# A change to a kernel

A Trainium2 kernel in raw Bass. Each change is traced through the code before it is run; then its result is given, and at the end why.

## The inputs

From the reference program:

~~~python
D_MODEL = 1024
BATCH = 1
SEQ = 256
DEPTH = 2
MEM_LEN = 256
N_BRANCHES = 4
MIX_WIDTH = D_MODEL // N_BRANCHES
HEAD_DIM = 64
MIX_HEADS = MIX_WIDTH // HEAD_DIM
NSA_CMP_LEN = 32
NSA_CMP_STRIDE = 16
NSA_SLC_LEN = 64
NSA_TOP_N = 8
NSA_WINDOW = 512
Q_BLOCK = 128
FORCE_BONUS = 1e4
N_BUCKETS = 32
MAX_DISTANCE = 128
RET_CHUNK = 128
ROPE_BASE = 10000.0
RET_NORM_EPS = 1e-5
RWKV_DECAY_LORA = 32
RWKV_AAA_LORA = 32
RWKV_GATE_LORA = 64
RWKV_GN_EPS = 64e-5
RWKV_SIZES = (MIX_WIDTH, MIX_WIDTH, MIX_WIDTH, RWKV_DECAY_LORA, RWKV_AAA_LORA, RWKV_GATE_LORA)
RWKV_COLS = sum(RWKV_SIZES)
CONV_WIDTH = 3
XA_HEADS = 4
XA_HEAD_DIM = D_MODEL // XA_HEADS
D_FF = 4 * D_MODEL
IN_SIZES = (MIX_WIDTH, 6 * HEAD_DIM, 3 * MIX_HEADS, 4 * MIX_WIDTH, RWKV_COLS, 3 * MIX_WIDTH, N_BRANCHES * D_MODEL)
IN_COLS = sum(IN_SIZES)
RMS_EPS = 1e-6
NEG_INF = -1e30
N_EVEN = (DEPTH + 1) // 2
N_ODD = DEPTH // 2
EPS = 1e-6
LRU_WIDTH = D_MODEL // 2
LRU_BLOCKS = 8
CONV_W = 4
LRU_C = 8.0
def setup_inputs(seed=0):
    out = dict(first_inputs(seed))
    for name, value in second_inputs(seed + 1).items():
        if name != "x":
            out[name + "_2"] = value
    return out
def setup_inputs(seed=0):
    import zlib
    import numpy as np
    out = dict(_drawn_inputs(seed))
    spreads = {}
    factors = {'nsa_cmp_pe': 5.785,
     'ret_norm_g': 5.321,
     'rwkv_w2': 3.366,
     'rwkv_a0': 2.883,
     'rwkv_k_k': 5.744,
     'rwkv_k_a': 4.569,
     'rwkv_ln_g': 5.78,
     'rwkv_ln_b': 6.197,
     'ln_xa_pre': 2.961,
     'ln_xa_post': 2.781,
     'ln_mlp_pre': 3.108,
     'ln_mlp_post': 3.304,
     'norm_mix_2': 6.098,
     'norm_ffn_2': 5.494,
     'norm_final_2': 8.184,
     'ev_conv_b_2': 6.596,
     'ev_ga_w_2': 3.684,
     'ev_ga_b_2': 27.174,
     'ev_gx_b_2': 8.0,
     'ev_f_b_2': 62.812,
     'od_gate_b_2': 8.0,
     'od_head_norm_2': 25.347}
    for name, (base, spread) in spreads.items():
        noise = np.random.default_rng([zlib.crc32(name.encode()), seed]).standard_normal(out[name].shape)
        drawn = base * np.exp(spread * noise) if base else spread * noise
        out[name] = jnp.asarray(drawn.astype(out[name].dtype))
    for name, factor in factors.items():
        out[name] = (out[name] * factor).astype(out[name].dtype)
    return out
~~~

## The kernel

This version passes the check below. Parts that the changes do not touch are left out, as marked.

~~~python
import math
from contextlib import ExitStack
import numpy as np
import concourse.bass as bass
from concourse import mybir
F32 = mybir.dt.float32
U32 = mybir.dt.uint32
I32 = mybir.dt.int32
ALU = mybir.AluOpType
ACT = mybir.ActivationFunctionType
AX = mybir.AxisListType.X
P = 128
D = 1024
T = 256
NT = T // P
KD = D // P
DEPTH = 2
HD = 64
H = 4
MW = H * HD
CH = 64
NC = T // CH
# ... lines 23 to 31 stand in the diff
NEXP = 8
BIG, SMALL = 128, 64
PAIRS = NEXP // 2
STEP = 256
UPS = FFE // STEP
LEVELS = [2, 4, 8, 16, 32, 64]
# ... lines 38 to 41 left out
    half = NBUCKET // 2
# ... lines 43 to 49 left out
PARAMS = dict([(n, DEPTH * KD) for n in GAINS] + [("peT", DEPTH * CMP_LEN), ("muT", DEPTH * 7)] + [(n, DEPTH * 2) for n in VECS]
              + [("convw", DEPTH * 6), ("convw2", 16)] + [(n, 4) for n in VEC2]
              + [("fb", 1), ("routw", KD * NEXP), ("gw2", 512), ("w2s", DEPTH * MW), ("a2s", DEPTH * MW), ("g2s", DEPTH * MW),
                 ("retg", DEPTH * MW), ("lng", DEPTH * MW), ("lnb", DEPTH * MW)])
PARAM_AT = dict(zip(PARAMS, np.cumsum([0] + list(PARAMS.values())).tolist()))
PARAM_W = sum(PARAMS.values())
GAIN_W = len(GAINS) * DEPTH * KD
def slabs_of(n):
    return [(c, min(c + 512, n)) for c in range(0, n, 512)]
IN_SLABS = ([(0, KS0), (KS0, RET0), (RET0, RET0 + 512), (RET0 + 512, RWKV0), (CONV0, CONV0 + 512), (CONV0 + 512, GATE0),
# ... lines 60 to 63 left out
def start_of(slabs, c0):
    return sum((c1 - b0) * D for b0, c1 in slabs[:[b for b, _ in slabs].index(c0)])
def tiled(w, slabs):
    return np.concatenate([w[:, c0:c1].reshape(KD, P, c1 - c0).transpose(1, 0, 2).ravel() for c0, c1 in slabs])
def stepped(w):
    return np.ascontiguousarray(w.reshape(KD, P, -1, STEP).transpose(2, 1, 0, 3)).reshape(-1, P, KD * STEP)
def in_twos(w):
# ... lines 71 to 77 stand in the diff
    return np.concatenate([lora, k, r, v], axis=1)
def by_parity(w, axis):
    shape = w.shape
    w = w.reshape(shape[:axis] + (2, 2, HD) + shape[axis + 1:])
    return np.ascontiguousarray(np.swapaxes(w, axis, axis + 1)).reshape(shape)
def laid_out(inputs):
    f = {n: np.asarray(v) for n, v in inputs.items()}
    o = {"x": f["x"], "mem": f["mem"]}
    o["w_in"] = np.stack([tiled(front(f["w_in"][l]), IN_SLABS) for l in range(DEPTH)])
    for n in ("w_mix_out", "xa_wq", "xa_wkv", "xa_wo", "ev_w_out_2", "od_w_out_2"):
        o[n] = np.stack([tiled(w, slabs_of(w.shape[1])) for w in f[n]])
# ... lines 89 to 95 stand in the diff
    o["mlp_w1"] = np.stack([in_twos(stepped(w)) for w in f["mlp_w1"]])
    o["ev_ffn_w13"] = np.concatenate([stepped(f["ev_ffn_w1_2"][0]), stepped(f["ev_ffn_w3_2"][0])], axis=2)
    o["od_exp_w13"] = np.stack([np.concatenate([stepped(f["od_exp_w1_2"][0][e]), stepped(f["od_exp_w3_2"][0][e])], axis=2) for e in range(NEXP)])
    for n in ("mlp_w2", "ev_ffn_w2_2", "od_exp_w2_2"):
        w = f[n] if n != "od_exp_w2_2" else f[n][0]
        o[n] = np.ascontiguousarray(w.reshape(w.shape[0], -1, 2, P, D).transpose(0, 1, 3, 2, 4)).reshape(w.shape[0], -1, P, 2 * D)
# ... lines 102 to 104 left out
    for n in GAINS:
        p[n] = f[n].reshape(DEPTH, KD, P).transpose(2, 0, 1)
    p["peT"] = f["nsa_cmp_pe"].transpose(2, 0, 1)
    p["muT"] = rwkv_order(f["rwkv_mu"]).reshape(DEPTH, 7, P).transpose(2, 0, 1)
    for n in VECS:
        p[n] = f[n].reshape(DEPTH, 2, P).transpose(2, 0, 1)
    p["convw"] = f["conv_w"].reshape(DEPTH, 3, 2, P).transpose(3, 0, 1, 2)
    p["convw2"] = f["ev_conv_w_2"][0].reshape(4, 4, P).transpose(2, 0, 1)
    for n in VEC2:
        p[n] = f[n][0].reshape(4, P).T
    p["fb"] = f["ev_f_b_2"].T
    p["routw"] = f["od_router_2"][0].reshape(KD, P, NEXP).transpose(1, 0, 2)
    p["gw2"] = f["od_gate_w2_2"][0]
    for n, src, row in (("w2s", "rwkv_w2", 0), ("a2s", "rwkv_a2", 32), ("g2s", "rwkv_g2", HD)):
        p[n] = np.zeros((P, DEPTH, MW), np.float32)
        p[n][row:row + f[src].shape[1]] = (by_parity(f[src], 2) if n == "g2s" else f[src]).transpose(1, 0, 2)
    for n, src in (("retg", f["ret_norm_g"]), ("lng", by_parity(f["rwkv_ln_g"], 1)), ("lnb", by_parity(f["rwkv_ln_b"], 1))):
        p[n] = np.broadcast_to(src, (P, DEPTH, MW))
    params = np.zeros((P, PARAM_W), np.float32)
    for n, v in p.items():
        params[0:v.shape[0], PARAM_AT[n]:PARAM_AT[n] + PARAMS[n]] = v.reshape(v.shape[0], -1)
# ... lines 126 to 131 left out
    o["bias"] = np.ascontiguousarray(table.reshape(NT, P, T, 2, 2).transpose(1, 0, 4, 3, 2)).reshape(P, -1)
# ... lines 133 to 138 left out
    o["lru_gate_w"] = gd.reshape(P, -1)
# ... lines 140 to 177 left out
        self.sem = ctx.enter_context(nc.semaphore(name))
# ... lines 179 to 185 left out
def build(nc, a, out):
# ... lines 187 to 193 left out
    def sem(name):
        return count_of(name).sem
    def value(s, count):
        return count if loop.reg is None else loop.reg * s.per_round + count
    def up(name, by=1):
        s = count_of(name)
        s.posted += by
        if loop.reg is not None:
            loop.touched[(s, "")] = s.per_round
        return by
    def at(name):
        return value(count_of(name), count_of(name).posted)
    def due(who, name, by=1):
        s = count_of(name)
        s.taken[who] = s.taken.get(who, 0) + by
        if loop.reg is not None:
            loop.touched[(s, who)] = s.per_round
        return value(s, s.taken[who])
# ... lines 212 to 229 left out
    with ctx:
# ... lines 231 to 241 left out
        work = sb("work", [P, 16 * UNIT])
        cst = sb("cst", [P, C_W])
        resets = sb("resets", [P, HC, CH])
        ps = ctx.enter_context(nc.psum_tensor("ps", [P, 8, 512], F32))
        stat = sb("stat", [P, 64])
        st2 = sb("st2", [P, 64])
        def U(n, units=1, off=0, size=None, parts=P):
            size = units * UNIT if size is None else size
            return work[0:parts, n * UNIT + off:n * UNIT + off + size]
        def banks(b, n=1, parts=P):
            return ps[0:parts, b:b + n, :].rearrange("p b c -> p (b c)")
        ident = cst[:, C_IDENT:C_IDENT + 128]
# ... lines 254 to 258 left out
        def param(name, pattern, parts=P, **sizes):
# ... lines 260 to 279 left out
        load, key, by_size, rank_f = (fbT[:, 6688 + 8 * i:6696 + 8 * i] for i in range(4))
# ... lines 281 to 322 left out
        def halves_of(n, half=0):
# ... lines 324 to 405 left out
        class Ring:
# ... lines 407 to 410 left out
            def load(self, sp, parts, end=None):
                n, b = self.loaded, self.loaded % len(self.bufs)
                self.loaded += 1
                self.ends.append(end or (self.used, 1))
                if n >= len(self.bufs):
                    name, by = self.ends[n - len(self.bufs)]
                    sp.wait_ge(sem(name), due("sp", name, by))
                full = f"{self.name}_full{b}"
                for dst, src in parts:
                    sp.dma_start(dst(self.bufs[b]), src).then_inc(sem(full), up(full, 16))
            def take(self, pe, parts=1):
                b = self.taken % len(self.bufs)
                self.taken += 1
                full = f"{self.name}_full{b}"
                pe.wait_ge(sem(full), due("pe", full, 16 * parts))
                return self.bufs[b]
        ringA, ringB = (Ring(n, [buf[:, i, :] for i in range(2)]) for n, buf in (("slabA", slabA), ("slabB", slabB)))
        up_rings = (Ring("up_a", [slabA[:, 0, :], slabA[:, 1, :]], "up_a"), Ring("up_b", [fbT[:, 0:4096]], "up_b"))
        down_rings = (Ring("down_a", [slabB[:, 0, :], slabB[:, 1, :]], "down_a"), Ring("down_b", [fbT[:, 4096:6144]], "down_b"))
        def block_of(w, start, width, parts=P):
            return bass.AP(tensor=w.tensor, offset=w.offset + start, ap=[[width, parts], [1, width]])
        def cols(w, slabs, c0):
            n = dict(slabs)[c0] - c0
            return (lambda s: s[:, 0:KD * n]), block_of(w, start_of(slabs, c0), KD * n)
# ... lines 435 to 443 left out
        def _(sp):
            def linear(w, n, ends, first=0):
                for c0, end in zip(range(first, n, 512), ends):
                    ringA.load(sp, [cols(w, slabs_of(n), c0)], end)
            def groups(n):
                return "proj_ready", n
            def whole(s):
                return s
            def ffn_steps(steps, gated, w13, w2, last=None):
                for n in range(steps + 1):
                    if n < steps and gated:
                        ringA.load(sp, [(whole, w13[n])], ("hidden_psum", 2) if n < plain_steps(gated) else ("up_products", 4))
                    elif n < steps and n % 2 == 0:
                        ringA.load(sp, [(whole, w13[n // 2])], ("hidden_psum", 4) if n < plain_steps(gated) else ("up_products", 4))
                    if n:
                        ringB.load(sp, [(whole, w2[n - 1])], last if n == steps else None)
            for t in range(NT):
                sp.dma_start(x[:, t, :], a["x"][0, t * P:(t + 1) * P, :]).then_inc(sem(f"x_loaded{t}"), up(f"x_loaded{t}", 16))
                if t == 0:
                    sp.dma_start(cst[:, 0:C_RMASK], a["consts"][:, 0:C_RMASK]).then_inc(sem("ident_loaded"), up("ident_loaded", 16))
# ... lines 464 to 472 stand in the diff
                    for half in range(2):
                        ringA.load(sp, [cols(w, IN_SLABS, GATE0 + m * D + half * 512)], groups(4) if (i, half) == (3, 0) else None)
                        if half == 0:
                            ringB.load(sp, [(whole, a["w_branch"][l, m])], ("side_psum", KD))
                rows = (None, ("rows_psum", 2))
                linear(a["w_mix_out"][l], D, rows)
                of_last_gates = 2
                for c0, n in ((0, of_last_gates + 2), (512, 4)):
                    ringA.load(sp, [cols(a["xa_wkv"][l], slabs_of(2 * D), c0)], groups(n))
                linear(a["xa_wq"][l], D, 2 * [groups(4)])
                linear(a["xa_wkv"][l], 2 * D, 2 * [groups(4)], first=D)
# ... lines 484 to 486 left out
            for (c0, _), n in zip(EVEN_SLABS, (1, 2, 2, 4, 4, 2)):
                ringA.load(sp, [cols(a["ev_w_in_2"], EVEN_SLABS, c0)], groups(n))
            linear(a["ev_w_out_2"][0], D, sums)
            ffn_steps(FF2 // STEP, True, a["ev_ffn_w13"], a["ev_ffn_w2_2"][0])
            for (c0, _), n in zip(ODD_SLABS, (1, 2, 2, 2, 2, 2, 2)):
                ringA.load(sp, [cols(a["od_w_in_2"], ODD_SLABS, c0)], groups(n))
            linear(a["od_w_out_2"][0], D, sums)
            sp.wait_ge(sem("experts_ranked"), due("sp", "experts_ranked"))
            of = {}
            def id_of(g, side):
                r = g // UPS + PAIRS * side
                if r not in of:
                    of[r] = sp.value_load(expert[:, r:r + 1], min_val=0, max_val=NEXP - 1)
                return of[r]
            def up_slab(g, side):
                if g < PAIRS * UPS:
                    up_rings[side].load(sp, [(whole, a["od_exp_w13"][bass.ds(id_of(g, side), 1), g % UPS, :, :].rearrange("e p n -> p (e n)"))])
            def down_slab(g, side):
                if g < PAIRS * UPS:
                    down_rings[side].load(sp, [(whole, a["od_exp_w2_2"][bass.ds(id_of(g, side), 1), g % UPS, :, :].rearrange("e p n -> p (e n)"))])
# ... lines 507 to 515 left out
            for t in (1, 0):
                sp.wait_ge(sem("result_rows"), due("sp", "result_rows"))
                sp.dma_start(out[0, t * P:(t + 1) * P, :], x[:, t, :]).then_inc(sem("result_out"), up("result_out", 16))
            sp.wait_ge(sem("result_out"), due("sp", "result_out", 32))
# ... lines 520 to 522 left out
        def _(pool):
            def row(ap1, parts):
                return bass.AP(tensor=ap1.tensor, offset=ap1.offset, ap=[[0, parts], [1, ap1.shape[0]]])
# ... lines 526 to 538 left out
            with nc.allow_non_contiguous_dma(reason="rows for every partition"):
# ... lines 540 to 556 left out
                pool.wait_ge(sem("nsa_done"), due("pool", "nsa_done", DEPTH))
# ... lines 558 to 562 left out
        def _(pe):
# ... lines 564 to 569 left out
            def group(pieces):
                g = proj["pe"]
                proj["pe"] += 1
                if proj["held"] == PROJ:
                    pe.wait_ge(sem("proj_free"), due("pe", "proj_free"))
                else:
                    proj["held"] += 1
                for lhs, rhs, rows, c0, n in pieces:
                    for k in range(KD):
                        last = mm(ps[0:rows, g % PROJ, c0:c0 + n], lhs(k), rhs(k), start=(k == 0), stop=(k == KD - 1))
                last.then_inc(sem("proj_ready"), up("proj_ready"))
# ... lines 581 to 588 left out
                    pe.wait_ge(sem("proj_free"), due("pe", "proj_free"))
# ... lines 590 to 608 left out
            def chT(slab, n, c0, width, dst=0):
                v = kview(slab, n)
                return (lambda k: v[:, k, c0:c0 + width]), (lambda k: hT[:, k, :]), width, dst, T
            def rowsof(slab, n, c0, width, t, dst=0, src=None):
                v, s = kview(slab, n), (hT if src is None else src)
                return (lambda k: s[:, k, t * P:(t + 1) * P]), (lambda k: v[:, k, c0:c0 + width]), P, dst, width
# ... lines 615 to 625 left out
            def split_groups(groups, then_T):
                first = proj["pe"]
                for g in range(first, first + len(groups)):
                    if proj["held"] == PROJ:
                        pe.wait_ge(sem("proj_free"), due("pe", "proj_free"))
                    else:
                        proj["held"] += 1
                proj["pe"] += len(groups)
                for t in range(NT):
# ... lines 635 to 637 left out
                    for g, pieces in enumerate(groups, first):
                        for p, (lhs, rhs, rows, c0, n) in enumerate(pieces):
                            for k in range(KD):
                                if g == first and p == 0 and k == KD // 2:
                                    take_hT(1)
                                last = mm(ps[0:rows, g % PROJ, c0 + t * P:c0 + (t + 1) * P], lhs(k), hT[:, k, t * P:(t + 1) * P], start=(k == 0), stop=(k == KD - 1))
# ... lines 644 to 654 left out
                last.then_inc(sem("weightsT_psum"), up("weightsT_psum"))
            def nsa(l):
                qT = U(2, size=512).rearrange("p (c t) -> p c t", c=2)
                kT = U(3, off=512, size=512).rearrange("p (b t) -> p b t", b=2)
                vr = U(4, size=256).rearrange("p (t c) -> p t c", t=NT)
                s = ringA.take(pe)
# ... lines 661 to 686 stand in the diff
                    n = NCMP if kind == 0 else (t + 1) * P
                    for h in range(H):
                        r = slice(HD * (h % 2), HD * (h % 2 + 1))
                        last = mm(ps[:, 4 + h % 2, h // 2 * n:(h // 2 + 1) * n],
                                  qT[r, h // 2, t * P:(t + 1) * P], kcT[r] if kind == 0 else kT[r, kind - 1, 0:n], start=True, stop=True)
                    last.then_inc(sem("scores"), up("scores"))
                nsa_scores(0)
                for i in range(3 * NT):
                    t, kind = i // 3, i % 3
                    next_inputs(i)
                    softmax_turn(NCMP if kind == 0 else (t + 1) * P)
# ... lines 698 to 701 left out
                    for h in range(H):
                        o = ps[HD * (h % 2):HD * (h % 2 + 1), 3, (h // 2) * T + t * P:(h // 2) * T + (t + 1) * P]
                        q = h % 2 * 2 + h // 2
                        if kind == 0:
                            last = mm(o, vc, PT[0:NCMP, q * P:(q + 1) * P], start=(t == 0 and h < 2), stop=False, skip_group_check=True)
                        else:
                            for s2 in range(t + 1):
                                last = mm(o, vr[:, s2, (kind - 1) * HD:kind * HD], PT[:, ((t + 1) * q + s2) * P:((t + 1) * q + s2 + 1) * P],
                                          start=False, stop=(kind == 2 and t == 1 and s2 == 1), skip_group_check=True)
                    last.then_inc(sem("attn_out"), up("attn_out"))
            def next_inputs(i):
                if i % 2 == 0:
                    side["slab"] = ringA.take(pe)
                s = side["slab"]
                if i < 4:
                    group([rowsof(s, 512, 0, 512, i % 2)])
                elif i < 6:
                    group([chT(s, 512, 256 * (i % 2) + P * j, P, T * j) for j in range(2)])
                else:
                    group([chT(s, 256, P * j, P, T * j) for j in range(2)])
            def rwkv_inputs(i):
                if i % 4 == 0:
                    side["slab"] = ringA.take(pe)
                n = 512 if i < 4 else CONV0 - RWKV0 - 512
                group([chT(side["slab"], n, P * (i % 4), P)])
# ... lines 727 to 898 left out
                pe.wait_ge(sem("proj_free"), due("pe", "proj_free", proj["held"]))
# ... lines 900 to 906 left out
                    pe.wait_ge(sem("proj_free"), due("pe", "proj_free"))
# ... lines 908 to 961 left out
                        pe.wait_ge(sem("proj_free"), due("pe", "proj_free"))
# ... lines 963 to 997 left out
                pe.wait_ge(sem("proj_free"), due("pe", "proj_free", proj["held"]))
# ... lines 999 to 1418 left out
            def turn_spread(parts):
                pe.wait_ge(sem("pick_gates"), due("pe", "pick_gates", len(parts) * NT))
# ... lines 1421 to 1515 left out
        def _(act):
            def A(o, i, f=ACT.Copy, **kw):
                nc.scalar.activation(o, i, f, **kw).then_inc(sem("act_order"), up("act_order"))
                act.wait_ge(sem("act_order"), at("act_order"))
            def take():
                act.wait_ge(sem("proj_ready"), due("act", "proj_ready"))
                b = proj["act"] % PROJ
                proj["act"] += 1
                return ps[:, b, :]
            def side_gates(n):
                for u in range(gated["act"], gated["act"] + n):
# ... lines 1527 to 1531 left out
                    nc.scalar.activation(half[:, T:2 * T], ps[:, side_bank(u), T:2 * T], ACT.Copy).then_inc(sem("side_gate"), up("side_gate"))
# ... lines 1533 to 1537 left out
            def paired_gates():
                while proj["act"] % PROJ != gate_pairs[0] % PROJ:
                    proj["act"] += 1
                for i, u in enumerate(gate_pairs):
                    for c in (slice(0, 4), slice(4, 7)):
                        nc.scalar.activation(gate_products(i)[:, c, :], take()[:, 0:(c.stop - c.start) * P].rearrange("p (c t) -> p c t", t=P), ACT.Copy).then_inc(sem("proj_free"), up("proj_free"))
                        act.wait_ge(sem("proj_free"), at("proj_free"))
# ... lines 1545 to 1549 left out
                    for j in range(2):
# ... lines 1551 to 1553 left out
                        nc.scalar.activation(half[:, T:2 * T], ps[:, b, j * T:(j + 1) * T], ACT.Copy).then_inc(sem(done), up(done))
                        act.wait_ge(sem(done), at(done))
                        nc.scalar.activation(half[:, 0:T], gate_joined(i)[:, 2 * j:2 * j + 2, :].rearrange("p q t -> p (q t)"), ACT.Sigmoid).then_inc(sem("side_gate"), up("side_gate"))
# ... lines 1557 to 1563 left out
            def two_heads(dst, h, p, scale=1.0, done=True):
                A(dst[:, h, :], p[0:HD, 0:T], scale=scale)
                nc.scalar.activation(dst[:, h + 1, :], p[HD:P, 0:T], ACT.Copy, scale=scale).then_inc(sem("proj_free"), up("proj_free"))
                act.wait_ge(sem("proj_free"), at("proj_free"))
            def load_root():
                A(stat[:, 60:61], stat[:, 60:61], ACT.Sqrt)
            def mean_square(rows, m):
                A(U(12), rows, ACT.Square, accum_out=m)
# ... lines 1572 to 1592 left out
            drained = list(range(DEPTH + 1))
            def ffn_products(steps, gated):
# ... lines 1595 to 1600 left out
                for i in range(plain_steps(gated), steps):
                    for w in range(1 + gated):
                        p = products_in(i, w, gated)
                        for part, c in enumerate((slice(0, 4), slice(4, 7))):
                            act.wait_ge(sem("up_products"), due("act", "up_products"))
                            nc.scalar.activation(p[:, c, :], ps[:, up_bank(i, w, part, steps), 0:(c.stop - c.start) * P].rearrange("p (c t) -> p c t", t=P), ACT.Copy).then_inc(sem("products_out"), up("products_out"))
# ... lines 1607 to 1612 left out
                    if i == steps - 2:
                        act.wait_ge(sem("slabB_used"), accumulated)
                        nc.scalar.activation(U(12, size=512), ps[:, 1, :], ACT.Copy).then_inc(sem("products_out"), up("products_out"))
# ... lines 1616 to 1621 left out
            for l in range(DEPTH):
# ... lines 1623 to 1628 left out
                vr = U(4, size=256).rearrange("p (t c) -> p t c", t=NT)
                def columns(dst):
                    nc.scalar.activation(dst, take()[:, 0:T], ACT.Copy).then_inc(sem("proj_free"), up("proj_free"))
                    act.wait_ge(sem("proj_free"), at("proj_free"))
                for i in range(2):
                    columns(qT[:, i, :])
# ... lines 1635 to 1651 stand in the diff
                qk, vg = (U(i).rearrange("p (t c) -> p t c", t=NT) for i in (6, 7))
                def next_inputs(i):
                    p, dst = take(), qk[:, i, :] if i < 2 else U(14 + (i - 4) // 2, off=512 * (i % 2), size=512)
                    if i in (2, 3):
                        A(vg[:, i - 2, 0:MW], p[:, 0:MW])
                        nc.scalar.activation(vg[:, i - 2, MW:2 * MW], p[:, MW:2 * MW], ACT.Silu).then_inc(sem("proj_free"), up("proj_free"))
                        act.wait_ge(sem("proj_free"), at("proj_free"))
                    else:
                        nc.scalar.activation(dst, p, ACT.Copy).then_inc(sem("proj_free"), up("proj_free"))
                        act.wait_ge(sem("proj_free"), at("proj_free"))
                for t in range(NT):
                    for kind, n in enumerate((NCMP, (t + 1) * P, (t + 1) * P)):
                        softmax(n)
                        next_inputs(3 * t + kind)
                nc.scalar.activation(stat[:, 60:61], stat[:, 60:61], ACT.Copy).then_inc(sem("ret_inputs"), up("ret_inputs"))
                act.wait_ge(sem("ret_inputs"), at("ret_inputs"))
                next_inputs(6)
                nc.scalar.activation(stat[:, 60:61], stat[:, 60:61], ACT.Copy).then_inc(sem("conv_inputs"), up("conv_inputs"))
                act.wait_ge(sem("conv_inputs"), at("conv_inputs"))
                act.wait_ge(sem("rwkv_z_cleared"), due("act", "rwkv_z_cleared"))
                for i in range(7):
# ... lines 1673 to 1675 left out
                    if i in (3, 6):
                        nc.scalar.activation(stat[:, 60:61], stat[:, 60:61], ACT.Copy).then_inc(sem("rwkv_inputs"), up("rwkv_inputs"))
# ... lines 1678 to 1680 left out
                A(lora[0:32], lora[0:32], ACT.Tanh)
                nc.scalar.activation(lora[HD:P], lora[HD:P], ACT.Sigmoid).then_inc(sem("rwkv_lora"), up("rwkv_lora"))
                act.wait_ge(sem("rwkv_lora"), at("rwkv_lora"))
                act.wait_ge(sem("rwkv_lora_psum"), due("act", "rwkv_lora_psum"))
                for b, name, dst in ((4, "rwkv_w0", rw_w), (5, "rwkv_a0", rw_a)):
                    for hp in range(2):
                        done = "rwkv_sigmoids" if b == 5 and hp else "act_order"
                        nc.scalar.activation(dst[:, hp, :], ps[:, b, hp * T:(hp + 1) * T], ACT.Sigmoid, bias=vecs[name][:, l, hp:hp + 1]).then_inc(sem(done), up(done))
# ... lines 1689 to 1691 left out
                A(rw_before, rw_before, ACT.Exp)
                A(rw_factor, rw_factor, ACT.Exp)
                A(rw_up, rw_cs, ACT.Exp)
# ... lines 1695 to 1705 left out
                for i in range(2):
                    nc.scalar.activation(xk[:, 2 * i:2 * i + 2, :].rearrange("p c t -> p (c t)"), take(), ACT.Copy).then_inc(sem("proj_free"), up("proj_free"))
                    act.wait_ge(sem("proj_free"), at("proj_free"))
                for u in range(cross_units):
# ... lines 1710 to 1713 left out
                    for c in (slice(0, 4), slice(4, 7)):
                        if u > 1 and c.start == 0:
                            act.wait_ge(sem("unit_taken"), due("act", "unit_taken"))
                        nc.scalar.activation(unit_products(u)[:, c, :], take()[:, 0:(c.stop - c.start) * P].rearrange("p (c t) -> p c t", t=P), ACT.Copy).then_inc(sem("proj_free"), up("proj_free"))
                        act.wait_ge(sem("proj_free"), at("proj_free"))
                    units_out.append(count_of("proj_free").posted)
                act.wait_ge(sem("unit_taken"), due("act", "unit_taken", 2))
                for t in range(NT):
                    act.wait_ge(sem("cross_out_psum"), due("act", "cross_out_psum"))
                    nc.scalar.activation(xo[:, :, t * P:(t + 1) * P], banks(2 * t, 2).rearrange("p (c t) -> p c t", c=KD), ACT.Copy).then_inc(sem("cross_out"), up("cross_out"))
# ... lines 1724 to 1730 left out
            nc.scalar.activation(U(2, off=0, size=256, parts=8), take()[0:8, 0:T], ACT.Identity, bias=fb[:, 0:1]).then_inc(sem("proj_free"), up("proj_free"))
            act.wait_ge(sem("proj_free"), at("proj_free"))
            act.wait_ge(sem("lru_pad"), due("act", "lru_pad"))
            for i in range(2):
                nc.scalar.activation(xr[:, 2 * i:2 * i + 2, 3:T + 3], take().rearrange("p (c t) -> p c t", c=2), ACT.Copy).then_inc(sem("proj_free"), up("proj_free"))
                act.wait_ge(sem("proj_free"), at("proj_free"))
            for i in range(2):
                nc.scalar.activation(yr[:, 2 * i:2 * i + 2, :].rearrange("p c t -> p (c t)"), take(), ACT.Copy).then_inc(sem("proj_free"), up("proj_free"))
                act.wait_ge(sem("proj_free"), at("proj_free"))
            nc.scalar.activation(stat[:, 60:61], stat[:, 60:61], ACT.Copy).then_inc(sem("even_inputs"), up("even_inputs"))
# ... lines 1741 to 1749 left out
            nc.scalar.activation(U(2, off=768, size=256, parts=8), U(2, off=768, size=256, parts=8), ACT.Ln, bias=1.0).then_inc(sem("lru_exp"), up("lru_exp"))
# ... lines 1751 to 1754 left out
            for w, n in enumerate(("ev_ga_b_2", "ev_gx_b_2")):
                for c in range(4):
                    done = "lru_sigmoids" if w and c == 3 else "act_order"
                    nc.scalar.activation(lru[w][:, c * T:(c + 1) * T], banks(4 + 2 * w, 2)[:, c * T:(c + 1) * T], ACT.Sigmoid, bias=vec2[n][:, c:c + 1]).then_inc(sem(done), up(done))
# ... lines 1759 to 1771 left out
            for t in range(NT):
                nc.scalar.activation(fv[:, t, :], take(), ACT.Copy).then_inc(sem("proj_free"), up("proj_free"))
                act.wait_ge(sem("proj_free"), at("proj_free"))
            nc.scalar.activation(stat[:, 60:61], stat[:, 60:61], ACT.Copy).then_inc(sem("even_inputs"), up("even_inputs"))
# ... lines 1776 to 1782 left out
            def fox_turned(g):
                act.wait_ge(sem("fox_turned"), due("act", "fox_turned"))
                n = 512 * (g // 2 + 1)
                nc.scalar.activation(fox_PT(g), banks(6, 2)[:, 512 * (g == 1):512 * (g == 1) + n], ACT.Copy).then_inc(sem("fox_PT"), up("fox_PT"))
                act.wait_ge(sem("fox_PT"), at("fox_PT"))
            def fox_columns(t):
                act.wait_ge(sem("fox_out_psum"), due("act", "fox_out_psum"))
                nc.scalar.activation(merged[:, 4:8, t * P:(t + 1) * P], ps[:, 3, :].rearrange("p (c t) -> p c t", c=4), ACT.Copy).then_inc(sem("fox_out"), up("fox_out"))
# ... lines 1791 to 1805 left out
            nc.scalar.activation(U(15, off=0, size=256, parts=16), take()[0:16, 0:T], ACT.Copy).then_inc(sem("proj_free"), up("proj_free"))
            act.wait_ge(sem("proj_free"), at("proj_free"))
            nc.scalar.activation(stat[:, 60:61], stat[:, 60:61], ACT.Copy).then_inc(sem("gla_inputs"), up("gla_inputs"))
            act.wait_ge(sem("gla_inputs"), at("gla_inputs"))
            def columns_in(dst, i, sc):
                nc.scalar.activation(dst[:, 2 * i:2 * i + 2, :].rearrange("p c t -> p (c t)"), take(), ACT.Copy, scale=sc).then_inc(sem("proj_free"), up("proj_free"))
                act.wait_ge(sem("proj_free"), at("proj_free"))
            def rows_in(dst, i, f):
                half, t = i // 2, i % 2
                nc.scalar.activation(dst[:, t, 512 * half:512 * (half + 1)], take(), f).then_inc(sem("proj_free"), up("proj_free"))
                act.wait_ge(sem("proj_free"), at("proj_free"))
# ... lines 1817 to 1838 left out
            nc.scalar.activation(stat[:, 60:61], stat[:, 60:61], ACT.Copy).then_inc(sem("gla_v"), up("gla_v"))
# ... lines 1840 to 1859 left out
            with act.If(fullest <= 8 * BIG):
# ... lines 1861 to 1866 left out
                for g in range(1, PAIRS * UPS):
                    act.wait_ge(sem("up_products"), due("act", "up_products"))
                    nc.scalar.activation(products_a[:, 0:4, :], ps[:, 0, 0:4 * P].rearrange("p (c n) -> p c n", n=P), ACT.Copy).then_inc(sem("products_out"), up("products_out"))
# ... lines 1870 to 1874 left out
                    nc.scalar.activation(products_a[:, 4:7, :], ps[:, 0, 0:3 * P].rearrange("p (c n) -> p c n", n=P), ACT.Copy).then_inc(sem("products_out"), up("products_out"))
# ... lines 1876 to 1887 left out
        def _(dve):
            v = nc.vector
            def V(ins):
                ins.then_inc(sem("dve_order"), up("dve_order"))
                dve.wait_ge(sem("dve_order"), at("dve_order"))
# ... lines 1893 to 1902 left out
            def copy(o, i):
                V(v.tensor_copy(o, i))
# ... lines 1905 to 2018 left out
            def ffn_products(steps, gated):
# ... lines 2020 to 2048 left out
                def combine(i, w, d, done="dve_order"):
                    p = products_in(i, w, gated)
                    both = U(2, off=512, size=2 * P).rearrange("p (c t) -> p c t", c=2)
                    dve.wait_ge(sem("products_out"), due("dve", "products_out", 2))
                    add(d[:, 0:4:3, :], p[:, 1:4:2, :], p[:, 0:1, :].broadcast_to([P, 2, P]))
                    add(both, p[:, 2:5:2, :], d[:, 3:4, :].broadcast_to([P, 2, P]))
                    add(d[:, 1:3, :], both, p[:, 5:7, :])
                    v.tensor_tensor(d[:, 3, :], both[:, 1, :], p[:, 2, :], ALU.add).then_inc(sem(done), up(done))
# ... lines 2057 to 2111 left out
                hidden(i, "hidden_ready")
                first_tokens()
                if gated:
                    up_sums(i + 1, 1)
                second_tokens()
                if gated:
                    gate_of(i + 1)
                hidden(i + 1, "hidden_ready")
            V(v.memset(stat[:, :], 0.0))
            V(v.memset(resets[:, :, :], 1.0))
            v.memset(resets[:, :, 0:1], 0.0).then_inc(sem("cleared"), up("cleared"))
            dve.wait_ge(sem("cleared"), at("cleared"))
            dve.wait_ge(sem("gains_loaded"), due("dve", "gains_loaded", 16))
            for t in range(NT):
                dve.wait_ge(sem(f"x_loaded{t}"), due("dve", f"x_loaded{t}", 16))
                norm_rows(x, hrows, t)
                norm_columns(gT["ln_mix_pre"][:, 0, :], hT, t)
            for l in range(DEPTH):
                if l == 0:
# ... lines 2131 to 2137 stand in the diff
                        norm_rows(mem, U(10, 2).rearrange("p (n d) -> p n d", n=NT), t, 4)
                dve.wait_ge(sem("cmp_inputs"), due("dve", "cmp_inputs"))
                for c in range(2):
                    win = kT[:, c, :].rearrange("p (n l) -> p n l", l=CMP_STRIDE)
                    for half in range(2):
                        r = slice(half * CMP_STRIDE, (half + 1) * CMP_STRIDE)
                        done = "cmp_windows" if c and half else "dve_order"
                        v.tensor_tensor(X[HD * half:HD * (half + 1), c, :, :], win[:, half:half + NCMP, :], peT[:, l, r].unsqueeze(1).broadcast_to([HD, NCMP, CMP_STRIDE]), ALU.add).then_inc(sem(done), up(done))
                        dve.wait_ge(sem(done), at(done))
                if l == 0:
# ... lines 2148 to 2155 stand in the diff
                    dve.wait_ge(sem("bias_table"), due("dve", "bias_table", 16))
                    dve.wait_ge(sem("decay_loaded"), due("dve", "decay_loaded", 16))
                g3 = U(4, off=512, size=24).rearrange("p (t c a b) -> p t a c b", t=NT, c=2, a=2)
                for t in range(NT):
                    for kind, n in enumerate((NCMP, (t + 1) * P, (t + 1) * P)):
                        def gate():
# ... lines 2162 to 2165 left out
                        softmax(n, HD ** -0.5, bias[:, t, :, :, CMP_LEN - 1::CMP_STRIDE] if kind == 0 else bias[:, t, :, :, 0:n], gate, after="attn_out" if t or kind else None)
# ... lines 2167 to 2195 left out
                def head_norm(o3, src, n, eps, parts, tmp3):
                    m, q = st2[0:parts, 32:32 + n], st2[0:parts, 48:48 + n]
                    red(m, src, ALU.add)
                    ts(m, m, 1.0 / HD, None, ALU.mult)
                    sub(o3, src, m.unsqueeze(2).broadcast_to([parts, n, HD]))
# ... lines 2201 to 2203 left out
                    mul(o3, o3, q.unsqueeze(2).broadcast_to([parts, n, HD]))
# ... lines 2205 to 2218 left out
                V(v.memset(cu[:, :, 0:2], 0.0))
# ... lines 2220 to 2226 left out
                def lerp(c0, c1, done):
# ... lines 2228 to 2349 left out
                    dve.wait_ge(sem("proj_free"), units_out.pop(0))
# ... lines 2351 to 2367 left out
                    dve.wait_ge(sem("proj_free"), units_out.pop(0))
# ... lines 2369 to 2522 left out
            parts = gla_cs.rearrange("p h (n a t) -> p (h n) a t", n=NT, a=2)
# ... lines 2524 to 2648 left out
            with dve.If(fullest <= 8 * BIG):
# ... lines 2650 to 2664 left out
                def take_slots(p, first, bank, n):
                    dve.wait_ge(sem("slots_a_psum"), due("dve", "slots_a_psum", n))
                    src, ks = slots_psum(bank, n), slice(first, first + 2 * n)
                    gains = gain[:, ks, :].rearrange("p (b k) o -> p b k o", k=2)
                    then(v.tensor_tensor(slots_a(p)[:, ks, :].rearrange("p (b k) c -> p b k c", k=2), src[:, :, :, 0:BIG], gains.broadcast_to([P, n, 2, BIG]), ALU.mult))
                    v.tensor_tensor(slots_b(p)[:, ks, :].rearrange("p (b k) c -> p b k c", k=2), src[:, :, :, BIG:BIG + SMALL], gains.broadcast_to([P, n, 2, SMALL]), ALU.mult).then_inc(sem("slots_a"), up("slots_a"))
# ... lines 2671 to 2804 left out
            with dve.Else():
# ... lines 2806 to 2808 left out
                v.tensor_copy(U(4, off=64, size=T, parts=NEXP), ps[0:NEXP, 1, 0:T]).then_inc(sem("router_T"), up("router_T"))
# ... lines 2810 to 2833 left out
def kernel(**inputs):
# ... lines 2835 to 2842 left out
    for key, value in arrays.items():
        args[key[3:]] = nc.dram_tensor(key, value.shape, _mybir.dt.from_np(value.dtype), kind="ExternalInput").ap()
# ... lines 2845 to 2848 left out
~~~

## The check

Each version is built for the chip and then run in the instruction-level simulator with its race detector on. The run must end, and the outputs must be finite and agree with the reference within bounds. A version can fail by a data race, a semaphore race, a deadlock, NaN or inf, wrong values, a read of memory that it has not written, or a refusal by the build. The simulator fills memory that was never written with NaN and refuses most reads of bytes that still belong to an earlier tile. The race detector takes semaphore waits and drains, with what follows from them, as order. Queue order serves between TensorE's matmuls and transposes, except in the row-tile case below; on another engine it does not order a compute instruction's write after an earlier compute instruction's read, whatever the distance. It also counts as data races, when nothing orders them, two engines on one PSUM bank and 32-partition quadrant, reads included; two matmuls from different row tiles of one tiling mode into one bank and quadrant; and two Pool instructions in which different Q7 cores both read or both write the same 16 partitions, the cores being counted from each operand's start partition. A wait on an engine's compute instruction covers its earlier compute instructions. Most reads of SBUF or PSUM bytes last written under another tensor's name are refused, padding included.

## Change 1, to the kernel above

~~~diff
--- before.py
+++ after.py
@@ -23,9 +23,10 @@
 HC = H * NC
 UNIT = 1024
 Q0, KV0, G0, RET0, RWKV0, CONV0, GATE0 = np.cumsum([0, MW, 8 * HD, 3 * H, 4 * MW, 3 * MW + 128, 3 * MW]).tolist()
-VS0, KS0 = KV0 + 2 * HD, KV0 + 3 * HD
+KS0, VS0 = KV0 + 2 * HD, KV0 + 6 * HD
 CMP_LEN, CMP_STRIDE = 32, 16
 NCMP = (T - CMP_LEN) // CMP_STRIDE + 1
+CMP_ROWS = 32
 NBUCKET = 32
 NEG = -1e30
 FF1, FF2, FFE = 4096, 2816, 3584
@@ -71,7 +72,7 @@
     return np.ascontiguousarray(w.reshape(-1, 2, P, KD * STEP).transpose(0, 2, 1, 3)).reshape(-1, P, 2 * KD * STEP)
 def front(w):
     q, kc, vc, ks, vs, kw, vw, rest = np.split(w, [MW + HD * i for i in range(7)], axis=1)
-    w = np.concatenate([q, kc, vc, vs, ks, ks, kw, kw, vw, rest], axis=1)
+    w = np.concatenate([q, kc, vc, ks, ks, kw, kw, vs, vw, rest], axis=1)
     return np.concatenate([w[:, :RWKV0], rwkv_order(w[:, RWKV0:CONV0]), w[:, CONV0:]], axis=1)
 def rwkv_order(w):
     r, k, v, lora = np.split(w, [MW, 2 * MW, 3 * MW], axis=1)
@@ -89,7 +90,7 @@
     o["ev_w_in_2"] = tiled(f["ev_w_in_2"][0], EVEN_SLABS)
     o["od_w_in_2"] = tiled(f["od_w_in_2"][0], ODD_SLABS)
     cw = f["nsa_cmp_w"].reshape(DEPTH, 2, 2, CMP_STRIDE, HD, HD).transpose(0, 2, 4, 1, 3, 5).reshape(DEPTH, P, 2, CMP_STRIDE, HD)
-    o["nsa_cmp_w"] = np.concatenate([np.concatenate([cw[:, :, 0], cw[:, :, 0]], axis=3).reshape(DEPTH, P, -1), cw[:, :, 1].reshape(DEPTH, P, -1)], axis=2)
+    o["nsa_cmp_w"] = np.concatenate([cw[:, :, 0], cw[:, :, 1]], axis=3).reshape(DEPTH, P, -1)
     wb = f["w_branch"].copy()
     wb[:, 2] = by_parity(wb[:, 2], 1)
     o["w_branch"] = np.ascontiguousarray(wb.reshape(DEPTH, 4, 2, P, D).transpose(0, 1, 3, 2, 4)).reshape(DEPTH, 4, P, 2 * D)
@@ -464,9 +465,9 @@
             sp.dma_start(prm[:, 0:GAIN_W], a["params"][:, 0:GAIN_W]).then_inc(sem("gains_loaded"), up("gains_loaded", 16))
             for l in range(DEPTH):
                 w = a["w_in"][l]
-                for c0, n in ((0, 4), (KS0, 3)):
-                    ringA.load(sp, [cols(w, IN_SLABS, c0)], groups(n))
-                ringA.load(sp, [(lambda s: s[:, 0:3 * CMP_STRIDE * HD], a["nsa_cmp_w"][l])], ("cmp_psum", 1))
+                for c0 in (0, KS0):
+                    ringA.load(sp, [cols(w, IN_SLABS, c0)], groups(3))
+                ringA.load(sp, [(lambda s: s[:, 0:2 * CMP_STRIDE * HD], a["nsa_cmp_w"][l])], ("cmp_psum", 1))
                 for c0, n in ((RET0, 2), (RET0 + 512, 2), (CONV0, 2), (CONV0 + 512, 1), (RWKV0, 4), (RWKV0 + 512, 3)):
                     ringA.load(sp, [cols(w, IN_SLABS, c0)], groups(n))
                 for i, m in enumerate(SIDE):
@@ -661,26 +662,27 @@
                 split_groups([[chT(s, KS0, c0, P)] for c0 in (Q0, Q0 + P, KV0)], hrows)
                 if l == 0:
                     pe.wait_ge(sem("consts_loaded"), due("pe", "consts_loaded", 16))
-                group([rowsof(s, KS0, VS0, HD, t, HD * t) for t in range(NT)])
                 n = RET0 - KS0
                 s = ringA.take(pe)
                 group([chT(s, n, 0, P)])
                 group([chT(s, n, P, P)])
-                group([rowsof(s, n, 2 * P, n - 2 * P, t, P * t) for t in range(NT)])
+                group([rowsof(s, n, VS0 - KS0, RET0 - VS0, t, (RET0 - VS0) * t) for t in range(NT)])
                 if l == 0:
                     norm_T(U(10, 2).rearrange("p (n d) -> p n d", n=NT))
                 cw = ringA.take(pe)
-                ck = cw[:, 0:CMP_STRIDE * P].rearrange("p (l e) -> p l e", l=CMP_STRIDE)
-                cv = cw[:, CMP_STRIDE * P:CMP_STRIDE * (P + HD)].rearrange("p (l e) -> p l e", l=CMP_STRIDE)
-                X = U(5, size=2 * NCMP * CMP_STRIDE).rearrange("p (c n l) -> p c n l", c=2, l=CMP_STRIDE)
+                ckv = cw[:, 0:CMP_STRIDE * P].rearrange("p (l e) -> p l e", l=CMP_STRIDE)
+                both = U(5, size=2 * CMP_ROWS * CMP_STRIDE).rearrange("p (m l) -> p m l", l=CMP_STRIDE)
                 pe.wait_ge(sem("cmp_windows"), due("pe", "cmp_windows"))
                 for i in range(CMP_STRIDE):
-                    mm(ps[:, 3, 0:NCMP], ck[:, i, :], X[:, 0, :, i], start=(i == 0), stop=(i == CMP_STRIDE - 1))
-                for i in range(CMP_STRIDE):
-                    last = mm(ps[0:NCMP, 3, 64:64 + HD], X[:, 1, :, i], cv[:, i, :], start=(i == 0), stop=(i == CMP_STRIDE - 1))
+                    last = mm(ps[0:CMP_ROWS + NCMP, 3, 0:P], both[:, 0:CMP_ROWS + NCMP, i], ckv[:, i, :], start=(i == 0), stop=(i == CMP_STRIDE - 1))
                 last.then_inc(sem("cmp_psum"), up("cmp_psum"))
                 kcT = U(4, off=256, size=NCMP)
                 vc = U(4, off=320, size=HD, parts=NCMP)
+                kc_rows = U(4, off=384, size=HD, parts=NCMP)
+                pe.wait_ge(sem("cmp_rows"), due("pe", "cmp_rows"))
+                for half in range(2):
+                    last = mm(ps[HD * half:HD * (half + 1), 7, 0:NCMP], kc_rows, ident[0:NCMP, 0:NCMP], start=True, stop=True)
+                last.then_inc(sem("cmp_turned"), up("cmp_turned"))
                 pe.wait_ge(sem("cmp_ready"), due("pe", "cmp_ready"))
                 def nsa_scores(i):
                     t, kind = i // 3, i % 3
@@ -1635,17 +1637,15 @@
                 two_heads(U(3, parts=HD, size=512).rearrange("p (b t) -> p b t", b=2), 0, take())
                 nc.scalar.activation(stat[:, 60:61], stat[:, 60:61], ACT.Copy).then_inc(sem("cmp_inputs"), up("cmp_inputs"))
                 act.wait_ge(sem("cmp_inputs"), at("cmp_inputs"))
-                nc.scalar.activation(vr[:, :, 0:HD], take()[:, 0:2 * HD].rearrange("p (t c) -> p t c", t=NT), ACT.Copy).then_inc(sem("proj_free"), up("proj_free"))
-                act.wait_ge(sem("proj_free"), at("proj_free"))
                 if l == 0:
                     act.wait_ge(sem("mem_loaded"), due("act", "mem_loaded", 16))
                     for t in range(NT):
                         mean_square(mem[:, t, :], stat[:, 4 + t:5 + t])
                 for i in range(2):
                     columns(kT[:, i, :])
-                p = take()[:, 0:2 * P].rearrange("p (t c) -> p t c", t=NT)
-                A(vr[:, :, HD:P], p[:, :, 0:HD])
-                nc.scalar.activation(U(4, off=512, size=24).rearrange("p (t c) -> p t c", t=NT), p[:, :, HD:HD + 12], ACT.Sigmoid).then_inc(sem("proj_free"), up("proj_free"))
+                p = take()[:, 0:NT * (RET0 - VS0)].rearrange("p (t c) -> p t c", t=NT)
+                A(vr[:, :, :], p[:, :, 0:P])
+                nc.scalar.activation(U(4, off=512, size=24).rearrange("p (t c) -> p t c", t=NT), p[:, :, P:P + 12], ACT.Sigmoid).then_inc(sem("proj_free"), up("proj_free"))
                 act.wait_ge(sem("proj_free"), at("proj_free"))
                 nc.scalar.activation(stat[:, 60:61], stat[:, 60:61], ACT.Copy).then_inc(sem("nsa_inputs"), up("nsa_inputs"))
                 act.wait_ge(sem("nsa_inputs"), at("nsa_inputs"))
@@ -2131,7 +2131,7 @@
                     dve.wait_ge(sem("consts_loaded"), due("dve", "consts_loaded", 16))
                     dve.wait_ge(sem("params_loaded"), due("dve", "params_loaded", 16))
                 kT = U(3, parts=HD, size=512).rearrange("p (b t) -> p b t", b=2)
-                X = U(5, size=2 * NCMP * CMP_STRIDE).rearrange("p (c n l) -> p c n l", c=2, l=CMP_STRIDE)
+                X = U(5, size=2 * CMP_ROWS * CMP_STRIDE).rearrange("p (c n l) -> p c n l", c=2, l=CMP_STRIDE)[:, :, 0:NCMP, :]
                 if l == 0:
                     mem = merged[:, :, :].rearrange("p k t -> p (k t)").rearrange("p (n d) -> p n d", n=NT)
                     for t in range(NT):
@@ -2148,8 +2148,11 @@
                     for t in range(NT):
                         norm_columns(None, memT, t)
                 dve.wait_ge(sem("cmp_psum"), due("dve", "cmp_psum"))
-                copy(U(4, off=256, size=NCMP), ps[:, 3, 0:NCMP])
-                v.tensor_copy(U(4, off=320, size=HD, parts=NCMP), ps[0:NCMP, 3, 64:64 + HD]).then_inc(sem("cmp_ready"), up("cmp_ready"))
+                v.tensor_copy(U(4, off=384, size=HD, parts=NCMP), ps[0:NCMP, 3, 0:HD]).then_inc(sem("cmp_rows"), up("cmp_rows"))
+                dve.wait_ge(sem("cmp_rows"), at("cmp_rows"))
+                copy(U(4, off=320, size=HD, parts=NCMP), ps[CMP_ROWS:CMP_ROWS + NCMP, 3, HD:2 * HD])
+                dve.wait_ge(sem("cmp_turned"), due("dve", "cmp_turned"))
+                v.tensor_copy(U(4, off=256, size=NCMP), ps[:, 7, 0:NCMP]).then_inc(sem("cmp_ready"), up("cmp_ready"))
                 dve.wait_ge(sem("cmp_ready"), at("cmp_ready"))
                 dve.wait_ge(sem("nsa_inputs"), due("dve", "nsa_inputs"))
                 if l == 0:
~~~

### Trace

1. Hunks in order.
   - Constants: `KS0` becomes 384, `VS0` becomes 640, and `CMP_ROWS = 32` is new.
   - `front`: column order q, kc, vc, ks, ks, kw, kw, vs, vw.
   - `nsa_cmp_w`: k and v weights side by side, 128 columns per l.
   - SP: the first two slabs are released after 3 groups each; the compression slab is shorter.
   - PE: one group removed, one 16-step matmul chain into bank 3, two turning matmuls into bank 7, semaphores `cmp_rows` and `cmp_turned`.
   - ACT: one drain removed, `vr` written in one instruction.
   - DVE: the window view `X` has pitch 32, and there are three copies around the turn.

2. Do the columns agree? q takes 0..255, kc and vc 256..383, ks twice 384..511, kw twice 512..639, vs 640..703, vw 704..767, the gates 768..779; RET0 = 256 + 512 + 12 = 780. In the second slab n = 396 and `VS0 - KS0` = 256. `rowsof(s, n, VS0 - KS0, RET0 - VS0, t, (RET0 - VS0) * t)` puts 140 columns at 0 and 140, so 280 of a 512-column bank. ACT takes `[:, 0:NT * (RET0 - VS0)]`, then 0:128 into `vr` and 128:140 into the gates. `vr[:, s2, (kind - 1) * HD:kind * HD]` finds vs for kind 1 and vw for kind 2. All widths match.

3. Do group counts and drains match? PE issues three split groups, then two `chT`, then one `rowsof`: six. ACT takes two `columns`, one `two_heads`, two `columns(kT...)` and one p: six. The removed ACT drain goes with the removed PE group, and SP's `groups(3)` fits each slab. The bank phase for later groups shifts by one, but `g % PROJ` and `proj["act"] % PROJ` move together. `paired_gates` realigns ACT by a loop; PE's matching lines are left out.

4. Is the compression arithmetic right? NCMP = 224/16 + 1 = 15. For each i, `both[:, 0:CMP_ROWS + NCMP, i]` is a [128, 47] stationary operand with step 16, and `ckv[:, i, :]` is [128, 128]. Output row m, column e is the window m against weight column e. Rows 0..14 with columns 0..63 give k; rows 32..46 with columns 64..127 give v. The host layout keeps partitions as (half, dim) and stacks k and v on the last axis, which matches. The DVE read `ps[CMP_ROWS:CMP_ROWS + NCMP, 3, HD:2 * HD]` starts at partition 32, a quadrant start. Values in the rows that are used come out right.

5. Does the handshake close? PE posts `cmp_psum` on i = 15. DVE waits for it, writes `kc_rows` with `cmp_rows`, waits on its own post, copies vc and waits for `cmp_turned`. PE waits `cmp_rows`, issues both turns, posts `cmp_turned`, then waits `cmp_ready`. DVE copies bank 7 and posts `cmp_ready`. Each wait has one earlier post per layer, so there is no cycle. vc is covered by its ordered `copy` before `cmp_ready`.

6. Can bank 7 or bank 3 collide? In layer 0 `norm_T` may use high banks, but DVE's `norm_columns(None, memT, t)` precedes its `cmp_rows` post, on which PE waits before writing bank 7. DVE reads bank 3 for vc while PE writes bank 7: different banks. The two turns share row start 0 and go to output partitions 0 and 64. `nsa_scores` follows `cmp_ready`, so no conflict is printed.

7. Are the unit 4 slices disjoint? `vr` 0..255, kcT 256..270, vc 320..383, `kc_rows` 384..447, gates 512..535. They are. `ident[0:NCMP, 0:NCMP]` and `kc_rows` both start at partition 0 with 15 rows, so the contraction is legal.

8. Who writes every byte of `both`? The view covers U(5), 1024 elements, as m × 16 + l. DVE writes through `...[:, :, 0:NCMP, :]`: c = 0 fills elements 0..239, c = 1 fills 512..751, on partitions 0..63 for half 0 and 64..127 for half 1. PE reads m = 0..46, elements 0..751. For i = 0 the columns are at 0, 16, ..., 224 (written), then 240, 256, ..., 496 (m = 15..31, not written by these lines), then 512..736 (written). For i = 7 and i = 15 the same seventeen columns fall in the gap. The old packing had no gap: c = 1 began at 240.

9. Could something earlier have filled 240..511 of U(5)? The printed startup clears are `memset(stat[:, :], 0.0)` and `resets`, neither in `work`. Printed first-layer writes go to U(2), U(3), U(4), U(10, 2) and U(12); qk and vg in U(6), U(7) come later. `norm_rows(x, hrows, t)` writes `hrows`, whose place is left out; if it covers unit 5 the gap holds finite rows. In layer 1 earlier phases may have left data there, but layer 0 comes first. No printed line writes these bytes before PE reads them, and no memset is added.

10. If the gap is NaN, does it reach a used value? Stationary column m makes only output row m, so rows 15..31 of bank 3 become NaN, and DVE reads only 0..14 and 32..46. Later `attn_out` matmuls begin with `start=(t == 0 and h < 2)`. The Trainium skill's PSUM page says such a matmul clears the written bits over the bank in its quadrants, so later ones overwrite where the bit is clear. The NaN is not accumulated, and the outputs would stay right. The fault would be the read itself, or the NaN in PSUM on the way.

11. Weighing: layout, counts, handshake and banks hold. The one open place is the read of m = 15..31 in U(5) in layer 0, certain on every schedule if `hrows` or another omitted write does not cover it. The forecast is that the check stops at that read of never-written memory, with a sizeable chance that omitted lines had already filled unit 5 and the version passes.

Verdict before the run: it reads memory that it has not written, or goes out of bounds (chance of passing: 45 in 100).

### Result

The version read memory that it had not written, or went out of bounds.

~~~text
RuntimeError: Attempt to read data for sbuf tensor work (id: 13) accessed memory that's partially uninitialized
~~~

## Trying a fix

Steps 8 and 9 found it: tensor `work` (id 13) is partially uninitialized because `both[:, 0:CMP_ROWS + NCMP, i]` spans unwritten elements 240..511 of U(5). Finite filler must precede `cmp_windows`; clearing after `cmp_inputs`, beside the window writes, inherits their ordering.

~~~diff
--- before.py
+++ after.py
@@ -2138,4 +2138,6 @@
                         norm_rows(mem, U(10, 2).rearrange("p (n d) -> p n d", n=NT), t, 4)
                 dve.wait_ge(sem("cmp_inputs"), due("dve", "cmp_inputs"))
+                if l == 0:
+                    V(v.memset(U(5, off=NCMP * CMP_STRIDE, size=(CMP_ROWS - NCMP) * CMP_STRIDE), 0.0))
                 for c in range(2):
                     win = kT[:, c, :].rearrange("p (n l) -> p n l", l=CMP_STRIDE)
~~~

The memset covers 272 elements on 128 partitions, exactly the gap, and PE's wait on `cmp_windows` covers it. In layer 1 the gap keeps initialised bytes, unused in the result. Remaining risks are omitted users of unit 5 beyond the old 480 elements, and collisions on bank 7 or bank 3 that the first fault hid. The patch itself should close the reported read. Chance of passing: 77 in 100.

The patched version passed the check.

The pass confirms that clearing the 272 elements in layer 0 closes the read, and that the bank 3 and bank 7 accesses raise no complaint; the patched version was not run on a chip. The patch writes real bytes into the gap and changes no used value: it makes the refused read legal and so only quiets the check. It keeps all of the change and adds one layer 0 instruction ahead of `cmp_windows`. That unit 5 was free at elements 480..511 rested on left-out lines.

## Why change 1 failed

The rule that decides is the checker's: SBUF bytes must be written before a matmul reads them, whether or not the result is used. The message names no instruction, but the patch only adds a write of elements 240..511 of U(5), and the matmul over `both` is the first printed reader of them. The old code packed the halves `NCMP` rows apart and read each half alone, which protected it.

On a chip (not run) only the checker objects: the Trainium skill's TensorE page gives `lhsT.T @ rhs`, so column m of the stationary operand reaches output row m alone.

The trace in hindsight. Step 8 decided it by counting the written elements against the rows that PE reads. Step 9 rested on left-out lines, since the place of `hrows` is not printed; the result indicates that no omitted write covered the whole gap before the read. Step 10's reasoning, that the used rows stay right beside NaN, was not put to the test: the first run stopped at the read, and the patched run had finite bytes in the gap. No second fault was named. The patched version carries the same handshake and bank 7 turn, so the deadlock and collision questions of steps 5 and 6 are settled for the check.

To carry over. When a change pads two packed blocks to a larger pitch and one instruction reads across both, compare the elements written with the elements read, and find a writer for the padding before the first read.
